# A change to a kernel

A Trainium2 kernel in Tile. Each change is traced through the code before it is run; then its result is given, and at the end why.

## The inputs

From the reference program:

~~~python
D_MODEL = 1024
BATCH = 1
SEQ = 512
DEPTH = 2
DEC_BATCH = 8
DEC_SEQ = 4
PAST_LEN = 4096
PAGE_SIZE = 128
N_MIXERS = 2
N_CONV_LAYERS = (DEPTH + 1) // 2
N_RET_LAYERS = DEPTH // 2
CONV_WIDTH = 3
N_HEADS = 4
QK_DIM = D_MODEL
HEAD_DK = QK_DIM // N_HEADS
V_DIM = 2 * D_MODEL
HEAD_DV = V_DIM // N_HEADS
RET_IN = 2 * QK_DIM + 2 * V_DIM
CHUNK = 128
D_FF = -(-8 * D_MODEL // (3 * 256)) * 256
RMS_EPS = 1e-6
GN_EPS = 1e-6
ROPE_BASE = 10000.0
kernel_name = "hybrid_shortconv_retention_decode_step"
_drawn_inputs = setup_inputs
def setup_inputs(seed: int = 0) -> dict:
    key = jax.random.key(seed)
    ks = jax.random.split(key, 16)
    nrm = jax.random.normal
    D = D_MODEL
    return {
        "x_prompt": nrm(ks[0], (BATCH, SEQ, D), jnp.float32),
        "x_sample": nrm(ks[1], (DEC_BATCH, DEC_SEQ, D), jnp.float32),
        "state_conv": nrm(ks[2], (N_CONV_LAYERS, DEC_BATCH, CONV_WIDTH - 1, D), jnp.float32),
        "state_ret": 0.5 * nrm(ks[3], (N_RET_LAYERS, DEC_BATCH, N_HEADS, HEAD_DK, HEAD_DV), jnp.float32),
        "norm_mix": 1.0 + 0.02 * nrm(ks[4], (DEPTH, D), jnp.float32),
        "norm_ffn": 1.0 + 0.02 * nrm(ks[5], (DEPTH, D), jnp.float32),
        "conv_w_in": nrm(ks[6], (N_CONV_LAYERS, D, 3 * D), jnp.float32) * D ** -0.5,
        "conv_w": nrm(ks[7], (N_CONV_LAYERS, CONV_WIDTH, D), jnp.float32) * CONV_WIDTH ** -0.5,
        "conv_w_out": nrm(ks[8], (N_CONV_LAYERS, D, D), jnp.float32) * D ** -0.5,
        "ret_w_in": nrm(ks[9], (N_RET_LAYERS, D, RET_IN), jnp.float32) * D ** -0.5,
        "ret_gn": 1.0 + 0.02 * nrm(ks[10], (N_RET_LAYERS, V_DIM), jnp.float32),
        "ret_w_out": nrm(ks[11], (N_RET_LAYERS, V_DIM, D), jnp.float32) * V_DIM ** -0.5,
        "ffn_w_gate": nrm(ks[12], (DEPTH, D, D_FF), jnp.float32) * D ** -0.5,
        "ffn_w_up": nrm(ks[13], (DEPTH, D, D_FF), jnp.float32) * D ** -0.5,
        "ffn_w_down": nrm(ks[14], (DEPTH, D_FF, D), jnp.float32) * D_FF ** -0.5,
        "final_norm": 1.0 + 0.02 * nrm(ks[15], (D,), jnp.float32),
    }
def setup_inputs(seed=0):
    import zlib
    import numpy as np
    out = dict(_drawn_inputs(seed))
    spreads = {}
    factors = {'norm_ffn': 3.157, 'ret_gn': 7.439, 'final_norm': 2.848}
    for name, (base, spread) in spreads.items():
        noise = np.random.default_rng([zlib.crc32(name.encode()), seed]).standard_normal(out[name].shape)
        drawn = base * np.exp(spread * noise) if base else spread * noise
        out[name] = __import__('jax').numpy.asarray(drawn.astype(out[name].dtype))
    for name, factor in factors.items():
        out[name] = (out[name] * factor).astype(out[name].dtype)
    return out
~~~

## The kernel

This version passes the check below.

~~~python
from contextlib import ExitStack
import concourse.bass as bass
import concourse.tile as tile
from concourse import mybir
from concourse._compat import with_exitstack
F32 = mybir.dt.float32
F32R = mybir.dt.float32r
AF = mybir.ActivationFunctionType
ALU = mybir.AluOpType
P = 128
D = 1024
KT = D // P
SEQ = 512
NB = 8
DS = 4
NS = NB * DS
T = SEQ + NS
HT = T // 2
NH = 4
DV = 512
FF = 2816
FJ = FF // P
HJ = FJ // 2
PAST = 4096
EPS = 1e-6
NCONST = 512 + 32 + 2 + P + P + 8
NVEC = 80
def _gamma(h):
    return 1.0 - 2.0 ** (-5.0 - h)
@with_exitstack
def hybrid_decode_kernel(ctx: ExitStack, tc: tile.TileContext, a: dict, o: dict):
    nc = tc.nc
    const = ctx.enter_context(tc.tile_pool(name="const", bufs=1))
    resid = ctx.enter_context(tc.tile_pool(name="resid", bufs=1))
    wts = ctx.enter_context(tc.tile_pool(name="wts", bufs=3))
    ps = ctx.enter_context(tc.tile_pool(name="ps", bufs=4, space=bass.MemoryType.PSUM))
    uid = [0]
    def nm(s):
        uid[0] += 1
        return f"{s}_{uid[0]}"
    def psum():
        return ps.tile([P, 2, 512], F32, tag="mm", name=nm("mm"))
    cb = const.tile([P, NCONST], F32, tag="cb", name="cb")
    mask_p = cb[:, 0:512]
    mask_s = cb[:, 512:544]
    mask_r = cb[:, 544:546]
    ident = cb[:, 546 : 546 + P]
    mean_w = cb[:, 674 : 674 + P]
    vec = const.tile([P, NVEC], F32, tag="vec", name="vec")
    eps_t = const.tile([P, 1], F32, tag="eps", name="eps_t")
    nc.vector.memset(eps_t, EPS)
    def g_mix(layer, kt):
        return vec[:, layer * KT + kt : layer * KT + kt + 1]
    def g_ffn(layer, kt):
        return vec[:, 16 + layer * KT + kt : 16 + layer * KT + kt + 1]
    def w_cv(j, kt):
        return vec[:, 32 + j * KT + kt : 32 + j * KT + kt + 1]
    def g_ret(i):
        return vec[:, 56 + i : 57 + i]
    def g_fin(kt):
        return vec[:, 72 + kt : 73 + kt]
    x = [resid.tile([P, T], F32, tag=f"x{k}", name=f"x{k}") for k in range(KT)]
    xh = [resid.tile([P, T], F32R, tag=f"xh{k}", name=f"xh{k}") for k in range(KT)]
    xl = [resid.tile([P, T], F32R, tag=f"xl{k}", name=f"xl{k}") for k in range(KT)]
    sqacc = resid.tile([P, T], F32, tag="sqacc", name="sqacc")
    R = resid.tile([P, 2, HT], F32, tag="R", name="R")
    def load_piece(src, n):
        w = wts.tile([P, n], F32, tag="w", name=nm("w"))
        nc.sync.dma_start(w, src)
        wh = wts.tile([P, n], F32R, tag="wh", name=nm("wh"))
        wl = wts.tile([P, n], F32R, tag="wl", name=nm("wl"))
        nc.scalar.activation(wh, w, AF.Copy)
        nc.vector.tensor_sub(wl, w, wh.bitcast(F32))
        return wh, wl
    def mm3(out, lh, ll, rh, rl, start, stop):
        nc.tensor.matmul(out, lh, rh, start=start, stop=False)
        nc.tensor.matmul(out, lh, rl, start=False, stop=False)
        nc.tensor.matmul(out, ll, rh, start=False, stop=stop)
    def project(pt, wh, wl, off, ah, al, first=True, last=True):
        n = len(ah)
        for k in range(n):
            c = slice(off + k * P, off + (k + 1) * P)
            for i, (w, act) in enumerate(((wh, ah), (wh, al), (wl, ah))):
                for hf in range(2):
                    nc.tensor.matmul(
                        pt[:, hf, :HT],
                        w[:, c],
                        act[k][:, hf * HT : (hf + 1) * HT],
                        start=(first and k == 0 and i == 0),
                        stop=(last and k == n - 1 and i == 2),
                    )
    def halves(t):
        return t.rearrange("p (a b) -> p a b", a=2)
    def split(dh, dl, src):
        nc.scalar.activation(dh, src, AF.Copy)
        nc.vector.tensor_sub(dl, src, dh.bitcast(F32))
    def split_x(kt, gain):
        nc.scalar.activation(xh[kt], x[kt], AF.Copy, scale=gain)
        nc.vector.scalar_tensor_tensor(
            xl[kt], x[kt], gain, xh[kt].bitcast(F32), op0=ALU.mult, op1=ALU.subtract
        )
    def square_sum(kt, pool):
        if kt == 0:
            nc.gpsimd.tensor_tensor(sqacc, x[kt], x[kt], op=ALU.mult)
        else:
            sq = pool.tile([P, T], F32, tag="sq", name=nm("sq"))
            nc.gpsimd.tensor_tensor(sq, x[kt], x[kt], op=ALU.mult)
            nc.gpsimd.tensor_tensor(sqacc, sqacc, sq, op=ALU.add)
    def rms_scale():
        pt = psum()
        for hf in range(2):
            nc.tensor.matmul(
                pt[:, hf, :HT], mean_w, sqacc[:, hf * HT : (hf + 1) * HT], start=True, stop=True
            )
        nc.scalar.activation(R, pt[:, :, :HT], AF.Sqrt, bias=eps_t)
        nc.vector.reciprocal(R, R)
    def residual(kt, pt):
        nc.vector.tensor_add(halves(x[kt]), halves(x[kt]), pt[:, :, :HT])
    for kt in range(KT):
        nc.scalar.dma_start(x[kt], a["xT"][kt])
        if kt == 0:
            nc.scalar.dma_start(vec, a["vec"])
    nc.scalar.dma_start(cb, a["cb"])
    with ExitStack() as c0:
        tp = c0.enter_context(tc.tile_pool(name="cv", bufs=2))
        one = c0.enter_context(tc.tile_pool(name="cv1", bufs=1))
        fs = one.tile([P, KT, NB, 6], F32, tag="fs", name="fs")
        cs = one.tile([P, KT, 18], F32, tag="cs", name="cs")
        R2 = one.tile([P, 2, HT], F32, tag="R2", name="R2")
        yh = [one.tile([P, T], F32R, tag=f"yh{k}", name=f"yh{k}") for k in range(KT)]
        yl = [one.tile([P, T], F32R, tag=f"yl{k}", name=f"yl{k}") for k in range(KT)]
        st = one.tile([P, KT, NB, 2], F32, tag="st", name="st")
        nc.scalar.dma_start(st, a["st"])
        nc.gpsimd.tensor_copy(fs[:, :, :, 0:2], st)
        for kt in range(KT):
            split_x(kt, g_mix(0, kt))
            square_sum(kt, tp)
        for f in range(KT):
            pts = []
            for j in range(3):
                wh, wl = load_piece(a["cvin"][3 * f + j], KT * P)
                pt = psum()
                project(pt, wh, wl, 0, xh, xl)
                pts.append(pt)
                if f == 0 and j == 0:
                    rms_scale()
                    nc.vector.tensor_mul(R2, R, R)
            pb, pc, ph = pts
            bR = tp.tile([P, 2, HT], F32, tag="bR", name=nm("bR"))
            nc.vector.tensor_mul(bR, pb[:, :, :HT], R)
            cR = tp.tile([P, 2, HT], F32, tag="cR", name=nm("cR"))
            nc.vector.tensor_mul(cR, pc[:, :, :HT], R2)
            u = tp.tile([P, 2 + T], F32, tag="u", name=nm("u"))
            nc.gpsimd.memset(u[:, 0:2], 0.0)
            nc.vector.tensor_mul(halves(u[:, 2:]), cR, ph[:, :, :HT])
            nc.gpsimd.tensor_copy(
                fs[:, f, :, 2:6], u[:, 2 + SEQ :].rearrange("p (b s) -> p b s", b=NB)
            )
            y = tp.tile([P, T], F32, tag="y", name=nm("y"))
            ys = y[:, SEQ:].rearrange("p (b s) -> p b s", b=NB)
            nc.scalar.activation(y[:, :SEQ], u[:, 0:SEQ], AF.Copy, scale=w_cv(0, f))
            nc.vector.tensor_scalar_mul(ys, fs[:, f, :, 0:4], w_cv(0, f))
            for j in (1, 2):
                nc.vector.scalar_tensor_tensor(
                    y[:, :SEQ], u[:, j : j + SEQ], w_cv(j, f), y[:, :SEQ], op0=ALU.mult, op1=ALU.add
                )
                nc.vector.scalar_tensor_tensor(
                    ys, fs[:, f, :, j : j + 4], w_cv(j, f), ys, op0=ALU.mult, op1=ALU.add
                )
            nc.gpsimd.tensor_copy(cs[:, f, 0:2], u[:, SEQ : SEQ + 2])
            nc.gpsimd.tensor_copy(
                cs[:, f, 2:18].rearrange("p (b s) -> p b s", b=NB), fs[:, f, :, 4:6]
            )
            by = tp.tile([P, T], F32, tag="by", name=nm("by"))
            nc.vector.tensor_mul(by, y, bR.rearrange("p a b -> p (a b)"))
            split(yh[f], yl[f], by)
        nc.gpsimd.dma_start(o["conv"], cs)
        for n in range(KT):
            wh, wl = load_piece(a["cvout"][n], KT * P)
            pt = psum()
            project(pt, wh, wl, 0, yh, yl)
            residual(n, pt)
            split_x(n, g_ffn(0, n))
            square_sum(n, tp)
    def ffn(layer, next_gain):
        with ExitStack() as c1:
            tp = c1.enter_context(tc.tile_pool(name=f"ff{layer}", bufs=2))
            one = c1.enter_context(tc.tile_pool(name=f"ffh{layer}", bufs=1))
            hh = [one.tile([P, T], F32R, tag=f"hh{j}", name=nm("hh")) for j in range(HJ)]
            hl = [one.tile([P, T], F32R, tag=f"hl{j}", name=nm("hl")) for j in range(HJ)]
            for half in range(2):
                for jj in range(HJ):
                    j = half * HJ + jj
                    pts = []
                    for q in range(2):
                        wh, wl = load_piece(a["ffgu"][layer, 2 * j + q], KT * P)
                        pt = psum()
                        project(pt, wh, wl, 0, xh, xl)
                        pts.append(pt)
                        if j == 0 and q == 0:
                            rms_scale()
                    g = tp.tile([P, 2, HT], F32, tag="g", name=nm("g"))
                    nc.vector.tensor_mul(g, pts[0][:, :, :HT], R)
                    nc.scalar.activation(g, g, AF.Silu)
                    up = tp.tile([P, 2, HT], F32, tag="up", name=nm("up"))
                    nc.vector.tensor_mul(up, pts[1][:, :, :HT], R)
                    nc.gpsimd.tensor_tensor(up, up, g, op=ALU.mult)
                    split(hh[jj], hl[jj], up.rearrange("p a b -> p (a b)"))
                for n in range(KT):
                    src = a["ffdn"][layer, half * KT + n]
                    pt = psum()
                    wh, wl = load_piece(src[:, : 6 * P], 6 * P)
                    project(pt, wh, wl, 0, hh[:6], hl[:6], True, False)
                    wh, wl = load_piece(src[:, 6 * P :], 5 * P)
                    project(pt, wh, wl, 0, hh[6:], hl[6:], False, True)
                    residual(n, pt)
                    if half == 1:
                        if next_gain is not None:
                            split_x(n, next_gain(n))
                        square_sum(n, tp)
    ffn(0, lambda kt: g_mix(1, kt))
    with ExitStack() as c2:
        tp = c2.enter_context(tc.tile_pool(name="rt", bufs=2))
        one = c2.enter_context(tc.tile_pool(name="rt1", bufs=1))
        sp = c2.enter_context(tc.tile_pool(name="st", bufs=4))
        cos = one.tile([P, T], F32, tag="cos", name="cos")
        sin = one.tile([P, T], F32, tag="sin", name="sin")
        nc.sync.dma_start(cos, a["rope"][0])
        nc.sync.dma_start(sin, a["rope"][1])
        xsAB = one.tile([P, KT, P], F32R, tag="xsAB", name="xsAB")
        sqs = one.tile([P, P], F32, tag="sqs", name="sqs")
        kp = one.tile([P, 2, P], F32, tag="kp", name="kp")
        qm = one.tile([P, 2, 4, 2, 8], F32, tag="qm", name="qm")
        scp = one.tile([P, P], F32, tag="scp", name="scp")
        nc.gpsimd.memset(xsAB.bitcast(F32), 0.0)
        for z in (sqs, kp, qm, scp):
            nc.gpsimd.memset(z, 0.0)
        def padded(t, where):
            return t.rearrange("p (g c) -> p g c", g=4)[:, :, 8 * where : 8 * where + 8]
        def grouped(t):
            return t.rearrange("p (g c) -> p g c", g=4)
        for kt in range(KT):
            nc.scalar.activation(padded(xsAB[:, kt, :], 0), grouped(xh[kt][:, SEQ:].bitcast(F32)), AF.Copy)
            nc.scalar.activation(padded(xsAB[:, kt, :], 1), grouped(xl[kt][:, SEQ:].bitcast(F32)), AF.Copy)
        rN = one.tile([P, 5], F32, tag="rN", name="rN")
        def token_scale():
            for w in range(2):
                nc.vector.tensor_copy(padded(sqs, w), grouped(sqacc[:, SEQ:]))
            pt = psum()
            for tt in range(5):
                lhs = sqs if tt == 4 else sqacc[:, tt * P : (tt + 1) * P]
                nc.tensor.matmul(pt[:, 0, tt : tt + 1], lhs, mean_w[:, 0:1], start=True, stop=True)
            nc.scalar.activation(rN, pt[:, 0, 0:5], AF.Sqrt, bias=eps_t)
            nc.vector.reciprocal(rN, rN)
        rms_scale()
        token_scale()
        for h in range(NH):
            gam4 = _gamma(h) ** 4
            gt = tp.tile([P, 2, T], F32, tag="gt", name=nm("gt"), bufs=1)
            nc.sync.dma_start(gt, a["gtab"][h])
            nc.vector.tensor_mul(halves(gt[:, 0, :]), halves(gt[:, 0, :]), R)
            nc.vector.tensor_mul(halves(gt[:, 1, :]), halves(gt[:, 1, :]), R)
            rot = []
            qk = []
            for which in range(2):
                r = tp.tile([P, 2, T], F32, tag=f"rot{which}", name=nm("rot"), bufs=1)
                for dt in range(2):
                    wh, wl = load_piece(a["rtqk"][h, which * 2 + dt], KT * P)
                    pt = psum()
                    project(pt, wh, wl, 0, xh, xl)
                    nc.vector.tensor_mul(halves(r[:, dt, :]), pt[:, :, :HT], halves(gt[:, which, :]))
                t0 = tp.tile([P, T], F32, tag="rt0", name=nm("rt0"), bufs=1)
                t1 = tp.tile([P, T], F32, tag="rt1", name=nm("rt1"), bufs=1)
                nc.vector.tensor_mul(t1, r[:, 0, :], sin)
                nc.vector.tensor_mul(r[:, 0, :], r[:, 0, :], cos)
                nc.gpsimd.tensor_tensor(t0, r[:, 1, :], sin, op=ALU.mult)
                nc.gpsimd.tensor_tensor(r[:, 1, :], r[:, 1, :], cos, op=ALU.mult)
                nc.vector.tensor_sub(r[:, 0, :], r[:, 0, :], t0)
                nc.vector.tensor_add(r[:, 1, :], r[:, 1, :], t1)
                th = tp.tile([P, 2, SEQ], F32R, tag=f"qkh{which}", name=nm("qkh"), bufs=1)
                tl = tp.tile([P, 2, SEQ], F32R, tag=f"qkl{which}", name=nm("qkl"), bufs=1)
                split(th, tl, r[:, :, :SEQ])
                qk.append((th, tl))
                rot.append(r)
            qrot, krot = rot
            (qh, ql), (kh, kl) = qk
            for dt in range(2):
                qsrc = qrot[:, dt, SEQ:].rearrange("p (g r s) -> p g r s", g=4, r=2)
                for r in range(2):
                    nc.vector.tensor_scalar_mul(
                        qm[:, dt, :, r, 4 * r : 4 * r + 4], qsrc[:, :, r, :], gam4
                    )
                for w in range(2):
                    nc.gpsimd.tensor_copy(padded(kp[:, dt, :], w), grouped(krot[:, dt, SEQ:]))
            pv = [psum(), psum()]
            pvs = psum()
            for c in range(4):
                wh, wl = load_piece(a["rtv"][h, c], 2 * DV)
                for k2 in range(2):
                    kt = 2 * c + k2
                    cw = slice(k2 * DV, (k2 + 1) * DV)
                    for tt in range(4):
                        ts_ = slice(tt * P, (tt + 1) * P)
                        out = pv[tt // 2][:, tt % 2, :]
                        nc.tensor.matmul(out, xh[kt][:, ts_], wh[:, cw], start=(kt == 0), stop=False)
                        nc.tensor.matmul(out, xh[kt][:, ts_], wl[:, cw], start=False, stop=False)
                        nc.tensor.matmul(out, xl[kt][:, ts_], wh[:, cw], start=False, stop=(kt == KT - 1))
                    out = pvs[:, 0, :]
                    nc.tensor.matmul(out, xsAB[:, kt, :], wh[:, cw], start=(kt == 0), stop=False)
                    nc.tensor.matmul(out, xsAB[:, kt, :], wl[:, cw], start=False, stop=(kt == KT - 1))
            vh = tp.tile([P, 4, DV], F32R, tag="vyh", name=nm("vh"), bufs=1)
            vl = tp.tile([P, 4, DV], F32R, tag="vyl", name=nm("vl"), bufs=1)
            for tt in range(4):
                src = pv[tt // 2][:, tt % 2, :]
                nc.scalar.activation(vh[:, tt, :], src, AF.Copy, scale=rN[:, tt : tt + 1])
                nc.vector.scalar_tensor_tensor(
                    vl[:, tt, :], src, rN[:, tt : tt + 1], vh[:, tt, :].bitcast(F32),
                    op0=ALU.mult, op1=ALU.subtract,
                )
            vs = tp.tile([P, DV], F32, tag="vs", name=nm("vs"), bufs=1)
            nc.scalar.activation(vs, pvs[:, 0, :], AF.Copy, scale=rN[:, 4:5])
            pt = psum()
            for jt in range(4):
                for dt in range(2):
                    nc.tensor.transpose(
                        pt[:, jt // 2, (jt % 2) * 256 + dt * P : (jt % 2) * 256 + (dt + 1) * P],
                        krot[:, dt, jt * P : (jt + 1) * P], ident,
                    )
            knh = tp.tile([P, 2, 512], F32R, tag="skh", name=nm("knh"), bufs=1)
            knl = tp.tile([P, 2, 512], F32R, tag="skl", name=nm("knl"), bufs=1)
            nc.scalar.activation(knh, pt, AF.Copy)
            nc.vector.tensor_sub(knl, pt, knh.bitcast(F32))
            pt = psum()
            for dt in range(2):
                nc.tensor.transpose(pt[:, 0, dt * P : (dt + 1) * P], kp[:, dt, :], ident)
            kns = tp.tile([P, 2, 2 * P], F32, tag="kns", name=nm("kns"), bufs=1)
            for r in range(2):
                nc.vector.tensor_scalar_mul(kns[:, r, :], pt[:, 0, 0 : 2 * P], mask_r[:, r : r + 1])
            pt = psum()
            for dt in range(2):
                for jt in range(4):
                    c = slice((jt % 2) * 256 + dt * P, (jt % 2) * 256 + (dt + 1) * P)
                    mm3(
                        pt[:, dt, :], knh[:, jt // 2, c], knl[:, jt // 2, c],
                        vh[:, jt, :], vl[:, jt, :], jt == 0, jt == 3,
                    )
            so = sp.tile([P, 2, DV], F32, tag="S", name=nm("so"))
            nc.scalar.activation(so, pt, AF.Copy)
            nc.gpsimd.dma_start(o["retp"][h], so)
            gate = tp.tile([P, 4, T], F32, tag="gate", name=nm("gate"), bufs=1)
            for n in range(4):
                wh, wl = load_piece(a["rtg"][h, n], KT * P)
                pt = psum()
                project(pt, wh, wl, 0, xh, xl)
                g = halves(gate[:, n, :])
                nc.vector.tensor_mul(g, pt[:, :, :HT], R)
                nc.scalar.activation(g, g, AF.Silu)
                nc.gpsimd.tensor_scalar_mul(g, g, g_ret(h * 4 + n))
            shh = tp.tile([P, 1280], F32R, tag="skh", name=nm("sh"), bufs=1)
            sll = tp.tile([P, 1280], F32R, tag="skl", name=nm("sl"), bufs=1)
            sh, sl = [], []
            at = 0
            for jt in range(4):
                n = SEQ - jt * P
                pt = psum()
                js = slice(jt * P, (jt + 1) * P)
                for dt in range(2):
                    mm3(
                        pt[:, 0, :n], kh[:, dt, js], kl[:, dt, js],
                        qh[:, dt, jt * P :], ql[:, dt, jt * P :], dt == 0, dt == 1,
                    )
                sf = tp.tile([P, n], F32, tag="sf", name=nm("sf"), bufs=1)
                nc.vector.tensor_mul(sf, pt[:, 0, :n], mask_p[:, :n])
                th, tl = shh[:, at : at + n], sll[:, at : at + n]
                split(th, tl, sf)
                sh.append(th)
                sl.append(tl)
                at += n
            def normalized(src):
                bst = tp.tile([P, 6], F32, tag="bst", name=nm("bst"))
                mv = tp.tile([P, 2], F32, tag="mv", name=nm("mv"))
                rs = tp.tile([P, 1], F32, tag="rs", name=nm("rs"))
                nc.vector.bn_stats(bst, src)
                nc.vector.bn_aggr(mv, bst)
                nc.scalar.activation(rs, mv[:, 1:2], AF.Sqrt, bias=eps_t)
                nc.vector.reciprocal(rs, rs)
                yn = tp.tile([P, DV], F32, tag="yn", name=nm("yn"), bufs=2)
                nc.vector.tensor_scalar(yn, src, mv[:, 0:1], rs, op0=ALU.subtract, op1=ALU.mult)
                return yn
            for it in range(4):
                pt = psum()
                for jt in range(it + 1):
                    c = slice((it - jt) * P, (it - jt + 1) * P)
                    mm3(
                        pt[:, 0, :], sh[jt][:, c], sl[jt][:, c], vh[:, jt, :], vl[:, jt, :],
                        jt == 0, jt == it,
                    )
                yn = normalized(pt[:, 0, :])
                for n in range(4):
                    nc.tensor.transpose(pt[:, 1, n * P : (n + 1) * P], yn[:, n * P : (n + 1) * P], ident)
                gs = gate[:, :, it * P : (it + 1) * P]
                nc.vector.tensor_mul(gs, gs, pt[:, 1, :].rearrange("p (n t) -> p n t", n=4))
            pt = psum()
            for dt in range(2):
                nc.tensor.matmul(
                    pt[:, 0, :NS], kp[:, dt, :], qrot[:, dt, SEQ:], start=(dt == 0), stop=(dt == 1)
                )
            nc.vector.tensor_mul(
                scp.rearrange("p (g c) -> p g c", g=4)[:, :, 0:8], grouped(pt[:, 0, :NS]), grouped(mask_s)
            )
            po = psum()
            nc.tensor.matmul(po[:, 0, :], scp, vs, start=True, stop=False, skip_group_check=True)
            for r in range(2):
                Sg = []
                for g in range(4):
                    s = sp.tile([P, 2, DV], F32, tag="S", name=nm("S"))
                    nc.sync.dma_start(s, a["rets"][2 * g + r, h])
                    Sg.append(s)
                for dt in range(2):
                    for g in range(4):
                        nc.tensor.matmul(
                            po[32 * g : 32 * g + 8, 0, :], qm[:, dt, g, r, :], Sg[g][:, dt, :],
                            start=False, stop=(r == 1 and dt == 1), skip_group_check=True,
                        )
                    pu = [psum(), psum()]
                    for g in range(4):
                        gs = slice(32 * g, 32 * g + 32)
                        nc.tensor.matmul(
                            pu[g // 2][:, g % 2, :], kns[gs, r, dt * P : (dt + 1) * P], vs[gs, :],
                            start=True, stop=True,
                        )
                    for g in range(4):
                        nc.vector.scalar_tensor_tensor(
                            Sg[g][:, dt, :], Sg[g][:, dt, :], gam4, pu[g // 2][:, g % 2, :],
                            op0=ALU.mult, op1=ALU.add,
                        )
                for g in range(4):
                    nc.gpsimd.dma_start(o["rets"][2 * g + r, h], Sg[g])
            yns = normalized(po[:, 0, :])
            for n in range(4):
                nc.tensor.transpose(po[:, 1, n * P : (n + 1) * P], yns[:, n * P : (n + 1) * P], ident)
            gs = gate[:, :, SEQ:].rearrange("p n (g c) -> p n g c", g=4)
            nc.vector.tensor_mul(
                gs, gs, po[:, 1, :].rearrange("p (n g c) -> p n g c", n=4, g=4)[:, :, :, 0:8]
            )
            yhh = tp.tile([P, 4, T], F32R, tag="vyh", name=nm("yh"), bufs=1)
            yll = tp.tile([P, 4, T], F32R, tag="vyl", name=nm("yl"), bufs=1)
            yh = [yhh[:, n, :] for n in range(4)]
            yl = [yll[:, n, :] for n in range(4)]
            for n in range(4):
                split(yh[n], yl[n], gate[:, n, :])
            for n2 in range(4):
                wh, wl = load_piece(a["rtout"][h, n2], 2 * 4 * P)
                for n in range(2):
                    pt = psum()
                    project(pt, wh, wl, n * 4 * P, yh, yl)
                    kt = 2 * n2 + n
                    residual(kt, pt)
        for kt in range(KT):
            split_x(kt, g_ffn(1, kt))
            square_sum(kt, tp)
    ffn(1, None)
    with ExitStack() as c3:
        tp = c3.enter_context(tc.tile_pool(name="fin", bufs=3))
        rms_scale()
        for kt in range(KT):
            y = tp.tile([P, T], F32, tag="y", name=nm("y"))
            nc.vector.scalar_tensor_tensor(
                y, x[kt], g_fin(kt), R.rearrange("p a b -> p (a b)"), op0=ALU.mult, op1=ALU.mult
            )
            nc.sync.dma_start(o["yT"][kt], y)
def _tables(np):
    half = P
    inv = np.power(np.float32(10000.0), -np.arange(half, dtype=np.float32) / np.float32(half)).astype(np.float32)
    pos = np.concatenate([np.arange(SEQ), np.tile(PAST + np.arange(DS), NB)]).astype(np.float32)
    ang = (inv[:, None] * pos[None, :]).astype(np.float32).astype(np.float64)
    rope = np.stack([np.cos(ang), np.sin(ang)]).astype(np.float32)
    tp, ts = np.arange(SEQ), np.tile(np.arange(DS), NB)
    gtab = np.zeros((NH, 2, T))
    for h in range(NH):
        g = _gamma(h)
        gtab[h, 0] = np.concatenate([g ** (tp - (SEQ - 1.0)), g ** (ts - (DS - 1.0))])
        gtab[h, 1] = np.concatenate([g ** (SEQ - 1.0 - tp), g ** (DS - 1.0 - ts)]) / 16.0
    gtab = np.ascontiguousarray(np.broadcast_to(gtab[:, None], (NH, P, 2, T))).astype(np.float32)
    cb = np.zeros((P, NCONST), np.float32)
    j = np.arange(P)
    cb[:, 0:512] = np.arange(512)[None, :] >= j[:, None]
    i = np.arange(NS)
    jg, jr, js = j // 32, (j % 8) // 4, j % 4
    used = (j % 32) < 16
    ig, ir, is_ = i // 8, (i % 8) // 4, i % 4
    cb[:, 512:544] = (
        used[:, None] & (jg[:, None] == ig[None]) & (jr[:, None] == ir[None]) & (js[:, None] <= is_[None])
    )
    for r in range(2):
        cb[:, 544 + r] = used & (jr == r)
    cb[:, 546 : 546 + P] = np.eye(P)
    cb[:, 674 : 674 + P] = 1.0 / D
    return rope, gtab, cb
def kernel(**inputs):
    import numpy as np
    import concourse.bacc as _bacc
    import concourse.tile as _tile
    from concourse import mybir as _mybir
    from concourse.bass_utils import run_bass_kernel_spmd as _run
    w = {k: np.asarray(v) for k, v in inputs.items()}
    def pieces(m, kt):
        k, n = m.shape
        return m.reshape(kt, P, n // P, P).transpose(2, 1, 0, 3).reshape(n // P, P, kt * P)
    def tiles(v):
        return v.reshape(-1, P).T
    xs = np.concatenate([w["x_prompt"].reshape(SEQ, D), w["x_sample"].reshape(NS, D)])
    rope, gtab, cb = _tables(np)
    cvin = pieces(w["conv_w_in"][0], KT).reshape(3, KT, P, D).transpose(1, 0, 2, 3).reshape(3 * KT, P, D)
    gu = np.stack(
        [
            np.stack([pieces(w["ffn_w_gate"][l], KT), pieces(w["ffn_w_up"][l], KT)], axis=1).reshape(2 * FJ, P, D)
            for l in range(2)
        ]
    )
    dn = np.stack(
        [
            np.concatenate([pieces(w["ffn_w_down"][l][s * HJ * P : (s + 1) * HJ * P], HJ) for s in range(2)])
            for l in range(2)
        ]
    )
    rin = w["ret_w_in"][0]
    q = pieces(rin[:, 0:1024], KT).reshape(NH, 2, P, D)
    k = pieces(rin[:, 1024:2048], KT).reshape(NH, 2, P, D)
    rtv = rin[:, 2048:4096].reshape(4, 2, P, NH, DV).transpose(3, 0, 2, 1, 4).reshape(NH, 4, P, 2 * DV)
    rtg = pieces(rin[:, 4096:6144], KT).reshape(NH, 4, P, D)
    rout = np.stack(
        [pieces(w["ret_w_out"][0][h * DV : (h + 1) * DV], 4) for h in range(NH)]
    ).reshape(NH, 4, 2, P, 512).transpose(0, 1, 3, 2, 4).reshape(NH, 4, P, 1024)
    vec = np.concatenate(
        [
            tiles(w["norm_mix"]), tiles(w["norm_ffn"]), tiles(w["conv_w"][0]), tiles(w["ret_gn"][0]),
            tiles(w["final_norm"]),
        ],
        axis=1,
    )
    st = w["state_conv"][0].reshape(NB, 2, KT, P).transpose(3, 2, 0, 1)
    rets = w["state_ret"][0].reshape(NB, NH, 2, P, DV).transpose(0, 1, 3, 2, 4)
    ins = {
        "xT": xs.T.reshape(KT, P, T), "vec": vec, "cb": cb, "st": st, "cvin": cvin,
        "cvout": pieces(w["conv_w_out"][0], KT), "ffgu": gu, "ffdn": dn, "rope": rope, "gtab": gtab,
        "rtqk": np.concatenate([q, k], axis=1), "rtv": rtv, "rtg": rtg, "rtout": rout, "rets": rets,
    }
    outs = {
        "yT": (KT, P, T), "conv": (P, KT, 18), "retp": (NH, P, 2, DV), "rets": (NB, NH, P, 2, DV),
    }
    nc = _bacc.Bacc("TRN2", target_bir_lowering=False, num_devices=1)
    f32 = _mybir.dt.float32
    arrays, a, o = {}, {}, {}
    for name, v in ins.items():
        v = np.ascontiguousarray(v)
        arrays[f"in_{name}_dram"] = v
        a[name] = nc.dram_tensor(f"in_{name}_dram", v.shape, f32, kind="ExternalInput").ap()
    for name, shape in outs.items():
        o[name] = nc.dram_tensor(f"out_{name}_dram", shape, f32, kind="ExternalOutput").ap()
    with _tile.TileContext(nc) as tc:
        hybrid_decode_kernel(tc, a, o)
    r = _run(nc, [arrays], core_ids=[0])
    got = {name: r.results[0][f"out_{name}_dram"] for name in outs}
    y = got["yT"].reshape(D, T).T
    conv = got["conv"].transpose(2, 1, 0).reshape(18, D)
    retp = got["retp"].transpose(0, 2, 1, 3).reshape(1, 1, NH, 256, DV)
    rets_o = got["rets"].transpose(0, 1, 3, 2, 4).reshape(1, NB, NH, 256, DV)
    return (
        np.ascontiguousarray(y[:SEQ]).reshape(1, SEQ, D),
        np.ascontiguousarray(y[SEQ:]).reshape(NB, DS, D),
        np.ascontiguousarray(conv[:2]).reshape(1, 1, 2, D),
        np.ascontiguousarray(conv[2:]).reshape(1, NB, 2, D),
        np.ascontiguousarray(retp),
        np.ascontiguousarray(rets_o),
    )
~~~

## The check

Each version is built for the chip and then run in the instruction-level simulator with its race detector on. The run must end, and the outputs must be finite and agree with the reference within bounds. A version can fail by a data race, a semaphore race, a deadlock, NaN or inf, wrong values, a read of memory that it has not written, or a refusal by the build. The simulator fills memory that was never written with NaN and refuses most reads of bytes that still belong to an earlier tile. Tile gives a tile its slot at its first write; tiles of one tag take their slots in the order in which the code first writes them, while other ready work may be reordered; a deadlock over slots is found when the kernel is built.

## Change 1, to the kernel above

~~~diff
--- before.py
+++ after.py
@@ -23,7 +23,7 @@
 HJ = FJ // 2
 PAST = 4096
 EPS = 1e-6
-NCONST = 512 + 32 + 2 + P + P + 8
+NCONST = 512 + 32 + 2 * P + 4 * P + 2
 NVEC = 80
 def _gamma(h):
     return 1.0 - 2.0 ** (-5.0 - h)
@@ -43,12 +43,14 @@
     cb = const.tile([P, NCONST], F32, tag="cb", name="cb")
     mask_p = cb[:, 0:512]
     mask_s = cb[:, 512:544]
-    mask_r = cb[:, 544:546]
-    ident = cb[:, 546 : 546 + P]
-    mean_w = cb[:, 674 : 674 + P]
+    ident = cb[:, 544 : 544 + P]
+    mean_w = cb[:, 672 : 672 + P]
+    mask_r = cb[:, 1312:1314]
     vec = const.tile([P, NVEC], F32, tag="vec", name="vec")
-    eps_t = const.tile([P, 1], F32, tag="eps", name="eps_t")
-    nc.vector.memset(eps_t, EPS)
+    ones = const.tile([P, P], F32, tag="ones", name="ones")
+    nc.vector.memset(ones, 1.0)
+    expo = const.tile([P, 8], F32, tag="expo", name="expo")
+    nc.vector.memset(expo, -0.5)
     def g_mix(layer, kt):
         return vec[:, layer * KT + kt : layer * KT + kt + 1]
     def g_ffn(layer, kt):
@@ -63,7 +65,9 @@
     xh = [resid.tile([P, T], F32R, tag=f"xh{k}", name=f"xh{k}") for k in range(KT)]
     xl = [resid.tile([P, T], F32R, tag=f"xl{k}", name=f"xl{k}") for k in range(KT)]
     sqacc = resid.tile([P, T], F32, tag="sqacc", name="sqacc")
+    sqlast = resid.tile([P, T], F32, tag="sqlast", name="sqlast")
     R = resid.tile([P, 2, HT], F32, tag="R", name="R")
+    rN = resid.tile([P, 6], F32, tag="rN", name="rN")
     def load_piece(src, n):
         w = wts.tile([P, n], F32, tag="w", name=nm("w"))
         nc.sync.dma_start(w, src)
@@ -99,21 +103,40 @@
         nc.vector.scalar_tensor_tensor(
             xl[kt], x[kt], gain, xh[kt].bitcast(F32), op0=ALU.mult, op1=ALU.subtract
         )
-    def square_sum(kt, pool):
+    def square_sum(kt, pool, tag="sq", bufs=2):
         if kt == 0:
-            nc.gpsimd.tensor_tensor(sqacc, x[kt], x[kt], op=ALU.mult)
+            nc.scalar.activation(sqacc, x[kt], AF.Square)
+        elif kt == KT - 1:
+            nc.scalar.activation(sqlast, x[kt], AF.Square)
         else:
-            sq = pool.tile([P, T], F32, tag="sq", name=nm("sq"))
-            nc.gpsimd.tensor_tensor(sq, x[kt], x[kt], op=ALU.mult)
+            sq = pool.tile([P, T], F32, tag=tag, name=nm("sq"), bufs=bufs)
+            nc.scalar.activation(sq, x[kt], AF.Square)
             nc.gpsimd.tensor_tensor(sqacc, sqacc, sq, op=ALU.add)
-    def rms_scale():
+    def rsqrt(out, var, n):
+        nc.vector.tensor_scalar_add(out, var, EPS)
+        nc.gpsimd.tensor_tensor(out, out, expo[: out.shape[0], :n], op=ALU.pow)
+    def rms_scale(sample=False):
+        pt = psum()
+        cols = [slice(tt * P, (tt + 1) * P) for tt in range(4)] + [slice(T - P, T), slice(SEQ, T)]
+        for tt in range(6 if sample else 5):
+            for w, sq in enumerate((sqacc, sqlast)):
+                lhs = sq[:, cols[tt]]
+                nc.tensor.matmul(
+                    pt[: lhs.shape[1], 0, tt : tt + 1], lhs, mean_w[:, 0:1], start=(w == 0), stop=(w == 1)
+                )
+        rsqrt(rN[:, :5], pt[:, 0, :5], 5)
+        if sample:
+            rsqrt(rN[:NS, 5:6], pt[:NS, 0, 5:6], 1)
+        diag = sqlast
+        for tt in range(4):
+            nc.vector.tensor_scalar_mul(diag[:, tt * P : (tt + 1) * P], ident, rN[:, tt : tt + 1])
+        nc.vector.tensor_scalar_mul(diag[:, SEQ:], ident[:, P - NS :], rN[:, 4:5])
         pt = psum()
         for hf in range(2):
             nc.tensor.matmul(
-                pt[:, hf, :HT], mean_w, sqacc[:, hf * HT : (hf + 1) * HT], start=True, stop=True
+                pt[:, hf, :HT], ones, diag[:, hf * HT : (hf + 1) * HT], start=True, stop=True
             )
-        nc.scalar.activation(R, pt[:, :, :HT], AF.Sqrt, bias=eps_t)
-        nc.vector.reciprocal(R, R)
+        nc.scalar.activation(R, pt[:, :, :HT], AF.Copy)
     def residual(kt, pt):
         nc.vector.tensor_add(halves(x[kt]), halves(x[kt]), pt[:, :, :HT])
     for kt in range(KT):
@@ -142,7 +165,7 @@
                 pt = psum()
                 project(pt, wh, wl, 0, xh, xl)
                 pts.append(pt)
-                if f == 0 and j == 0:
+                if f == 0 and j == 1:
                     rms_scale()
                     nc.vector.tensor_mul(R2, R, R)
             pb, pc, ph = pts
@@ -197,7 +220,7 @@
                         pt = psum()
                         project(pt, wh, wl, 0, xh, xl)
                         pts.append(pt)
-                        if j == 0 and q == 0:
+                        if j == 0 and q == 1:
                             rms_scale()
                     g = tp.tile([P, 2, HT], F32, tag="g", name=nm("g"))
                     nc.vector.tensor_mul(g, pts[0][:, :, :HT], R)
@@ -222,38 +245,23 @@
     with ExitStack() as c2:
         tp = c2.enter_context(tc.tile_pool(name="rt", bufs=2))
         one = c2.enter_context(tc.tile_pool(name="rt1", bufs=1))
-        sp = c2.enter_context(tc.tile_pool(name="st", bufs=4))
+        sp = c2.enter_context(tc.tile_pool(name="st", bufs=8))
         cos = one.tile([P, T], F32, tag="cos", name="cos")
         sin = one.tile([P, T], F32, tag="sin", name="sin")
         nc.sync.dma_start(cos, a["rope"][0])
         nc.sync.dma_start(sin, a["rope"][1])
-        xsAB = one.tile([P, KT, P], F32R, tag="xsAB", name="xsAB")
-        sqs = one.tile([P, P], F32, tag="sqs", name="sqs")
-        kp = one.tile([P, 2, P], F32, tag="kp", name="kp")
         qm = one.tile([P, 2, 4, 2, 8], F32, tag="qm", name="qm")
-        scp = one.tile([P, P], F32, tag="scp", name="scp")
-        nc.gpsimd.memset(xsAB.bitcast(F32), 0.0)
-        for z in (sqs, kp, qm, scp):
-            nc.gpsimd.memset(z, 0.0)
-        def padded(t, where):
-            return t.rearrange("p (g c) -> p g c", g=4)[:, :, 8 * where : 8 * where + 8]
+        scp = one.tile([P, P], F32R, tag="scp", name="scp")
+        nc.gpsimd.memset(scp.bitcast(F32), 0.0)
+        nc.gpsimd.memset(qm, 0.0)
+        places = one.tile([NS, 4, P], F32R, tag="places", name="places")
+        nc.vector.tensor_copy(places, cb[:NS, 800 : 800 + 4 * P].rearrange("p (w c) -> p w c", w=4))
         def grouped(t):
             return t.rearrange("p (g c) -> p g c", g=4)
-        for kt in range(KT):
-            nc.scalar.activation(padded(xsAB[:, kt, :], 0), grouped(xh[kt][:, SEQ:].bitcast(F32)), AF.Copy)
-            nc.scalar.activation(padded(xsAB[:, kt, :], 1), grouped(xl[kt][:, SEQ:].bitcast(F32)), AF.Copy)
-        rN = one.tile([P, 5], F32, tag="rN", name="rN")
-        def token_scale():
-            for w in range(2):
-                nc.vector.tensor_copy(padded(sqs, w), grouped(sqacc[:, SEQ:]))
-            pt = psum()
-            for tt in range(5):
-                lhs = sqs if tt == 4 else sqacc[:, tt * P : (tt + 1) * P]
-                nc.tensor.matmul(pt[:, 0, tt : tt + 1], lhs, mean_w[:, 0:1], start=True, stop=True)
-            nc.scalar.activation(rN, pt[:, 0, 0:5], AF.Sqrt, bias=eps_t)
-            nc.vector.reciprocal(rN, rN)
-        rms_scale()
-        token_scale()
+        def placed(out, hi, lo, w):
+            nc.tensor.matmul(out, places[:, 2 * w, :], hi, start=True, stop=False)
+            nc.tensor.matmul(out, places[:, 2 * w + 1, :], lo, start=False, stop=True)
+        rms_scale(True)
         for h in range(NH):
             gam4 = _gamma(h) ** 4
             gt = tp.tile([P, 2, T], F32, tag="gt", name=nm("gt"), bufs=1)
@@ -290,8 +298,6 @@
                     nc.vector.tensor_scalar_mul(
                         qm[:, dt, :, r, 4 * r : 4 * r + 4], qsrc[:, :, r, :], gam4
                     )
-                for w in range(2):
-                    nc.gpsimd.tensor_copy(padded(kp[:, dt, :], w), grouped(krot[:, dt, SEQ:]))
             pv = [psum(), psum()]
             pvs = psum()
             for c in range(4):
@@ -305,9 +311,10 @@
                         nc.tensor.matmul(out, xh[kt][:, ts_], wh[:, cw], start=(kt == 0), stop=False)
                         nc.tensor.matmul(out, xh[kt][:, ts_], wl[:, cw], start=False, stop=False)
                         nc.tensor.matmul(out, xl[kt][:, ts_], wh[:, cw], start=False, stop=(kt == KT - 1))
-                    out = pvs[:, 0, :]
-                    nc.tensor.matmul(out, xsAB[:, kt, :], wh[:, cw], start=(kt == 0), stop=False)
-                    nc.tensor.matmul(out, xsAB[:, kt, :], wl[:, cw], start=False, stop=(kt == KT - 1))
+                    out = pvs[:NS, 0, :]
+                    nc.tensor.matmul(out, xh[kt][:, SEQ:], wh[:, cw], start=(kt == 0), stop=False)
+                    nc.tensor.matmul(out, xh[kt][:, SEQ:], wl[:, cw], start=False, stop=False)
+                    nc.tensor.matmul(out, xl[kt][:, SEQ:], wh[:, cw], start=False, stop=(kt == KT - 1))
             vh = tp.tile([P, 4, DV], F32R, tag="vyh", name=nm("vh"), bufs=1)
             vl = tp.tile([P, 4, DV], F32R, tag="vyl", name=nm("vl"), bufs=1)
             for tt in range(4):
@@ -317,8 +324,12 @@
                     vl[:, tt, :], src, rN[:, tt : tt + 1], vh[:, tt, :].bitcast(F32),
                     op0=ALU.mult, op1=ALU.subtract,
                 )
-            vs = tp.tile([P, DV], F32, tag="vs", name=nm("vs"), bufs=1)
-            nc.scalar.activation(vs, pvs[:, 0, :], AF.Copy, scale=rN[:, 4:5])
+            v2 = tp.tile([NS, 2, DV], F32R, tag="v2", name=nm("v2"), bufs=1)
+            nc.scalar.activation(v2[:, 0, :], pvs[:NS, 0, :], AF.Copy, scale=rN[:NS, 5:6])
+            nc.vector.scalar_tensor_tensor(
+                v2[:, 1, :], pvs[:NS, 0, :], rN[:NS, 5:6], v2[:, 0, :].bitcast(F32),
+                op0=ALU.mult, op1=ALU.subtract,
+            )
             pt = psum()
             for jt in range(4):
                 for dt in range(2):
@@ -332,10 +343,17 @@
             nc.vector.tensor_sub(knl, pt, knh.bitcast(F32))
             pt = psum()
             for dt in range(2):
-                nc.tensor.transpose(pt[:, 0, dt * P : (dt + 1) * P], kp[:, dt, :], ident)
-            kns = tp.tile([P, 2, 2 * P], F32, tag="kns", name=nm("kns"), bufs=1)
+                nc.tensor.transpose(pt[:NS, 0, dt * P : (dt + 1) * P], krot[:, dt, SEQ:], ident)
+            k2 = tp.tile([NS, 2, 2 * P], F32R, tag="k2", name=nm("k2"), bufs=1)
+            split(k2[:, 0, :], k2[:, 1, :], pt[:NS, 0, : 2 * P])
+            pt = psum()
+            placed(pt[:, 0, :], v2[:, 0, :], v2[:, 1, :], 0)
+            placed(pt[:, 1, : 2 * P], k2[:, 0, :], k2[:, 1, :], 1)
+            vs = tp.tile([P, DV], F32R, tag="vs", name=nm("vs"), bufs=1)
+            nc.scalar.activation(vs, pt[:, 0, :], AF.Copy)
+            kns = tp.tile([P, 2, 2 * P], F32R, tag="kns", name=nm("kns"), bufs=1)
             for r in range(2):
-                nc.vector.tensor_scalar_mul(kns[:, r, :], pt[:, 0, 0 : 2 * P], mask_r[:, r : r + 1])
+                nc.vector.tensor_scalar_mul(kns[:, r, :], pt[:, 1, : 2 * P], mask_r[:, r : r + 1])
             pt = psum()
             for dt in range(2):
                 for jt in range(4):
@@ -344,9 +362,10 @@
                         pt[:, dt, :], knh[:, jt // 2, c], knl[:, jt // 2, c],
                         vh[:, jt, :], vl[:, jt, :], jt == 0, jt == 3,
                     )
-            so = sp.tile([P, 2, DV], F32, tag="S", name=nm("so"))
-            nc.scalar.activation(so, pt, AF.Copy)
-            nc.gpsimd.dma_start(o["retp"][h], so)
+            for dt in range(2):
+                so = sp.tile([P, DV], F32, tag="S", name=nm("so"))
+                nc.scalar.activation(so, pt[:, dt, :], AF.Copy)
+                nc.gpsimd.dma_start(o["retp"][h, dt], so)
             gate = tp.tile([P, 4, T], F32, tag="gate", name=nm("gate"), bufs=1)
             for n in range(4):
                 wh, wl = load_piece(a["rtg"][h, n], KT * P)
@@ -382,8 +401,7 @@
                 rs = tp.tile([P, 1], F32, tag="rs", name=nm("rs"))
                 nc.vector.bn_stats(bst, src)
                 nc.vector.bn_aggr(mv, bst)
-                nc.scalar.activation(rs, mv[:, 1:2], AF.Sqrt, bias=eps_t)
-                nc.vector.reciprocal(rs, rs)
+                rsqrt(rs, mv[:, 1:2], 1)
                 yn = tp.tile([P, DV], F32, tag="yn", name=nm("yn"), bufs=2)
                 nc.vector.tensor_scalar(yn, src, mv[:, 0:1], rs, op0=ALU.subtract, op1=ALU.mult)
                 return yn
@@ -403,23 +421,26 @@
             pt = psum()
             for dt in range(2):
                 nc.tensor.matmul(
-                    pt[:, 0, :NS], kp[:, dt, :], qrot[:, dt, SEQ:], start=(dt == 0), stop=(dt == 1)
+                    pt[:NS, 0, :NS], krot[:, dt, SEQ:], qrot[:, dt, SEQ:], start=(dt == 0), stop=(dt == 1)
                 )
-            nc.vector.tensor_mul(
-                scp.rearrange("p (g c) -> p g c", g=4)[:, :, 0:8], grouped(pt[:, 0, :NS]), grouped(mask_s)
-            )
+            ss = tp.tile([NS, NS], F32, tag="ss", name=nm("ss"), bufs=1)
+            nc.vector.tensor_mul(ss, pt[:NS, 0, :NS], mask_s[:NS])
+            s2 = tp.tile([NS, 2, NS], F32R, tag="s2", name=nm("s2"), bufs=1)
+            split(s2[:, 0, :], s2[:, 1, :], ss)
+            placed(pt[:, 1, :NS], s2[:, 0, :], s2[:, 1, :], 1)
+            nc.scalar.activation(grouped(scp)[:, :, 0:8], grouped(pt[:, 1, :NS]), AF.Copy)
             po = psum()
             nc.tensor.matmul(po[:, 0, :], scp, vs, start=True, stop=False, skip_group_check=True)
             for r in range(2):
-                Sg = []
-                for g in range(4):
-                    s = sp.tile([P, 2, DV], F32, tag="S", name=nm("S"))
-                    nc.sync.dma_start(s, a["rets"][2 * g + r, h])
-                    Sg.append(s)
                 for dt in range(2):
+                    Sg = []
+                    for g in range(4):
+                        s = sp.tile([P, DV], F32, tag="S", name=nm("S"))
+                        nc.sync.dma_start(s, a["rets"][2 * g + r, h, dt])
+                        Sg.append(s)
                     for g in range(4):
                         nc.tensor.matmul(
-                            po[32 * g : 32 * g + 8, 0, :], qm[:, dt, g, r, :], Sg[g][:, dt, :],
+                            po[32 * g : 32 * g + 8, 0, :], qm[:, dt, g, r, :], Sg[g],
                             start=False, stop=(r == 1 and dt == 1), skip_group_check=True,
                         )
                     pu = [psum(), psum()]
@@ -431,11 +452,9 @@
                         )
                     for g in range(4):
                         nc.vector.scalar_tensor_tensor(
-                            Sg[g][:, dt, :], Sg[g][:, dt, :], gam4, pu[g // 2][:, g % 2, :],
-                            op0=ALU.mult, op1=ALU.add,
+                            Sg[g], Sg[g], gam4, pu[g // 2][:, g % 2, :], op0=ALU.mult, op1=ALU.add
                         )
-                for g in range(4):
-                    nc.gpsimd.dma_start(o["rets"][2 * g + r, h], Sg[g])
+                        nc.gpsimd.dma_start(o["rets"][2 * g + r, h, dt], Sg[g])
             yns = normalized(po[:, 0, :])
             for n in range(4):
                 nc.tensor.transpose(po[:, 1, n * P : (n + 1) * P], yns[:, n * P : (n + 1) * P], ident)
@@ -458,7 +477,7 @@
                     residual(kt, pt)
         for kt in range(KT):
             split_x(kt, g_ffn(1, kt))
-            square_sum(kt, tp)
+            square_sum(kt, tp, f"rt{kt % 2}", 1)
     ffn(1, None)
     with ExitStack() as c3:
         tp = c3.enter_context(tc.tile_pool(name="fin", bufs=3))
@@ -485,17 +504,16 @@
     cb = np.zeros((P, NCONST), np.float32)
     j = np.arange(P)
     cb[:, 0:512] = np.arange(512)[None, :] >= j[:, None]
-    i = np.arange(NS)
-    jg, jr, js = j // 32, (j % 8) // 4, j % 4
-    used = (j % 32) < 16
-    ig, ir, is_ = i // 8, (i % 8) // 4, i % 4
-    cb[:, 512:544] = (
-        used[:, None] & (jg[:, None] == ig[None]) & (jr[:, None] == ir[None]) & (js[:, None] <= is_[None])
-    )
+    n = np.arange(NS)
+    cb[:NS, 512:544] = (n[:, None] // DS == n[None] // DS) & (n[:, None] <= n[None])
+    cb[:, 544 : 544 + P] = np.eye(P)
+    cb[:, 672 : 672 + P] = 1.0 / D
+    here = (n[:, None] // 8 == j[None] // 32) & (n[:, None] % 8 == j[None] % 8)
+    place = (j[None] % 32) // 8
+    for w, at in enumerate(((0, 2), (1,), (0, 1), (2,))):
+        cb[:NS, 800 + w * P : 800 + (w + 1) * P] = here & np.isin(place, at)
     for r in range(2):
-        cb[:, 544 + r] = used & (jr == r)
-    cb[:, 546 : 546 + P] = np.eye(P)
-    cb[:, 674 : 674 + P] = 1.0 / D
+        cb[:, 1312 + r] = (j % 8) // 4 == r
     return rope, gtab, cb
 def kernel(**inputs):
     import numpy as np
@@ -540,14 +558,14 @@
         axis=1,
     )
     st = w["state_conv"][0].reshape(NB, 2, KT, P).transpose(3, 2, 0, 1)
-    rets = w["state_ret"][0].reshape(NB, NH, 2, P, DV).transpose(0, 1, 3, 2, 4)
+    rets = w["state_ret"][0].reshape(NB, NH, 2, P, DV)
     ins = {
         "xT": xs.T.reshape(KT, P, T), "vec": vec, "cb": cb, "st": st, "cvin": cvin,
         "cvout": pieces(w["conv_w_out"][0], KT), "ffgu": gu, "ffdn": dn, "rope": rope, "gtab": gtab,
         "rtqk": np.concatenate([q, k], axis=1), "rtv": rtv, "rtg": rtg, "rtout": rout, "rets": rets,
     }
     outs = {
-        "yT": (KT, P, T), "conv": (P, KT, 18), "retp": (NH, P, 2, DV), "rets": (NB, NH, P, 2, DV),
+        "yT": (KT, P, T), "conv": (P, KT, 18), "retp": (NH, 2, P, DV), "rets": (NB, NH, 2, P, DV),
     }
     nc = _bacc.Bacc("TRN2", target_bir_lowering=False, num_devices=1)
     f32 = _mybir.dt.float32
@@ -564,8 +582,8 @@
     got = {name: r.results[0][f"out_{name}_dram"] for name in outs}
     y = got["yT"].reshape(D, T).T
     conv = got["conv"].transpose(2, 1, 0).reshape(18, D)
-    retp = got["retp"].transpose(0, 2, 1, 3).reshape(1, 1, NH, 256, DV)
-    rets_o = got["rets"].transpose(0, 1, 3, 2, 4).reshape(1, NB, NH, 256, DV)
+    retp = got["retp"].reshape(1, 1, NH, 256, DV)
+    rets_o = got["rets"].reshape(1, NB, NH, 256, DV)
     return (
         np.ascontiguousarray(y[:SEQ]).reshape(1, SEQ, D),
         np.ascontiguousarray(y[SEQ:]).reshape(NB, DS, D),
~~~

### Trace

1. Hunks in order.
   - `NCONST` and the slices of `cb` move.
   - `eps_t` goes; `ones`, `expo`, `sqlast` and a resident `rN` of 6 columns arrive.
   - `square_sum` squares on ScalarE, with the last tile going to `sqlast`.
   - `rsqrt` and a new `rms_scale` arrive (two PSUM tiles), called at `j == 1` / `q == 1`.
   - Retention: `sp` gets 8 half-size slots; `xsAB`, `sqs`, `kp`, `padded` and `token_scale` go; `places`, `placed`, `v2`, `k2`, `ss`, `s2` arrive; `vs`, `kns`, `scp` become F32R.
   - State is moved per `dt`; the final squares use tags `rt0`/`rt1`.
   - Host tables and the layouts of `rets` and `retp` follow.

2. Constants. `NCONST` = 512+32+256+512+2 = 1314. The regions are 0:512, 512:544, 544:672, 672:800, 800:1312 and 1312:1314, the same in `_tables` and in the slices. No old name survives: `eps_t` stood in three places, all rewritten, and `padded`, `kp`, `sqs` and `xsAB` have no use left.

3. Does `rms_scale` sum correctly? Squares of kt 0..6 land in `sqacc` and kt 7 in `sqlast`. Per column, `start=(w == 0), stop=(w == 1)` issues two adjacent matmuls. By the Trainium skill's PSUM page, a start clears the bank's written-bits but keeps data, so column 1's start leaves column 0's finished value intact, and w=1 adds because w=0 set that column's bit. Columns 0..3 cover tokens 0..511, column 4 tokens 416..543, column 5 tokens 512..543 on 32 partitions. `rsqrt` reads `[:, :5]` and `[:NS, 5:6]`, all written.

4. Does the broadcast land? `diag` columns 0..511 are `ident` scaled by `rN[:, tt]`. Columns 512..543 are `ident[:, 96:128]` times `rN[:, 4]`: column c holds row 96+c, which is token 416+96+c = 512+c. `ones` sums each column, so every partition receives the token's scale. `diag` is `sqlast` overwritten in full after the matmuls read it; Tile orders that write after the reads. The next writer of `sqlast` is a later `square_sum`, ordered the same way.

5. Is `rsqrt` legal? VectorE reads one PSUM input and writes SBUF. GpSimd then has only SBUF operands: `out` and `expo`, memset to -0.5 over 8 columns, with n at most 5. The argument is a nonnegative mean or variance plus EPS, so the power is finite. Zero rows of `po` give 1e-6 to the -0.5, about 1000, times zero. Whether GpSimd takes `ALU.pow` in `tensor_tensor` the Trainium skill does not say; this remains a risk.

6. PSUM slots: four tiles of two banks. At conv f=0, pts[0] and pts[1] are live, then the column tile and the broadcast tile, four in all. Neither of the last two needs a later tile, so both release; j=2 then takes a freed slot, and `bR` frees pts[0]. In the FFN the count is likewise four. `R` is written before `g` reads it in trace order, and `R2` follows in conv. No cycle.

7. `places`: for token n, rows p with p//32 = n//8 and p%8 = n%8, at place (p%32)//8. w=0 puts hi at places 0 and 2 and lo at 1; w=1 puts hi at 0 and 1 and lo at 2; place 3 is zero. Products of a w=1 operand with a w=0 operand: hi·hi, hi·lo, lo·hi, 0. That is the three-term product. Token 13: group 1, p%8 = 5, rows 37, 45, 53. Each is multiplied by 1, so F32R values survive. The old `used` mask is covered by the zeros at place 3, and `mask_r` is `(j % 8) // 4 == r`.

8. `placed` writes all 128 partitions with start, then adds. `pt[:, 0, :]` and `pt[:, 1, :256]` lie in separate banks. Operands: K=32, both F32R, stationary 128 columns. `k2` comes from a transpose of a [128,32] slice to [32,128], twice, filling the 256 columns that `split` reads. `v2` reads `pvs[:NS]`, whose 24 matmuls begin with start at kt=0. All are written before reading; `split` and the v2 subtraction each have one PSUM input.

9. Scores. `krot` as stationary gives [32 keys, 32 queries], and the mask keeps the same batch with key ≤ query. After `placed(..., 1)`, `scp[p, 32g+c]` holds s[token(p), 8g+c]. The other columns of `scp` stay zero from the memset, written through an F32 bitcast before any head; heads rewrite only columns 0:8. `po` starts over 128 partitions, then the F32 matmuls add at `32*g`, M=8, where the bits are set.

10. Row tiles of `kns[gs]` by `vs[gs]`: g=0..3 write `pu[0]` banks 0 and 1, then `pu[1]` banks 0 and 1, all distinct, so no two row tiles share a bank.

11. State traffic. r=0, dt=0: four tiles in 8 slots, loaded from `a["rets"][2*g+r, h, dt]`, shape [128,512]. They are read by matmul, updated, stored. r=0, dt=1 takes the next four; r=1, dt=0 waits on stores that need nothing later. At h=3 the indices end at 7, 3, 1. The host reshapes [8,4,2,128,512] to [.,.,256,512]; `retp` is [4,2,128,512], equally direct.

12. Space in retention, bytes per partition with 32-byte rounding.
   - const: 5280+320+512+32 = 6144. resid: 24·2176 + 3·2176 + 32 = 58784. wts: 9·4096 = 36864. Together 101792.
   - rt1: 4352+512+512+2048 = 7424. st: 8·2048 = 16384.
   - rt: gt 4352, rot 8704, rt0/rt1 4352, qkh/qkl 16384, vyh/vyl 17408, v2 4096, vs 2048, skh/skl 10240, k2 2048, kns 2048, gate 8704, sf 2048, small 192, yn 4096, ss 128, s2 256: 87104.
   - Total 212704 against 208 KiB = 212992: 288 bytes remain. It fits by the SBUF page's figure, which is approximate. The tags `rt0`/`rt1` avoid 4352 more bytes, and their shape [P,T] matches the earlier users.

13. Other phases: FFN adds 47872+13056 to 101792, conv about 70 KiB, both far below. The final `square_sum` uses `rt0` for even kt and `rt1` for odd, one slot each; each square is consumed by the add on GpSimd before the slot is reused, so no wait closes a cycle.

14. Weighing. Arithmetic, bits, slots and layouts all close. Two open margins remain, both refusals of the build: 288 bytes of space, and `pow` on GpSimd. The riskiest new access is the reuse of `sqlast` as `diag`; it is closed by `diag = sqlast` being filled over all 544 columns after the matmuls of `for w, sq in enumerate((sqacc, sqlast))`. The forecast is a pass, with H as the alternative.

Verdict before the run: it passes the check (chance of passing: 80 in 100).

### Result

The version passed the check.

## Why change 1 passed

A near version was refused by the build:

~~~text
ValueError: Not enough space for pool "st" with 16 kb per partition, max_allocated=0 in MemoryType.SB. There was 11.875 kb per partition left
  Pool allocated at kernel.py:248
  line 580, in kernel: hybrid_decode_kernel(tc, a, o)
~~~

From that version to this one:

~~~diff
--- before.py
+++ after.py
@@ -104,5 +104,5 @@
             xl[kt], x[kt], gain, xh[kt].bitcast(F32), op0=ALU.mult, op1=ALU.subtract
         )
-    def square_sum(kt, pool):
+    def square_sum(kt, pool, tag="sq", bufs=2):
         if kt == 0:
             nc.scalar.activation(sqacc, x[kt], AF.Square)
@@ -110,5 +110,5 @@
             nc.scalar.activation(sqlast, x[kt], AF.Square)
         else:
-            sq = pool.tile([P, T], F32, tag="sq", name=nm("sq"))
+            sq = pool.tile([P, T], F32, tag=tag, name=nm("sq"), bufs=bufs)
             nc.scalar.activation(sq, x[kt], AF.Square)
             nc.gpsimd.tensor_tensor(sqacc, sqacc, sq, op=ALU.add)
@@ -478,5 +478,5 @@
         for kt in range(KT):
             split_x(kt, g_ffn(1, kt))
-            square_sum(kt, tp)
+            square_sum(kt, tp, f"rt{kt % 2}", 1)
     ffn(1, None)
     with ExitStack() as c3:
~~~

The tightest place is SBUF in the retention scope. The near version took its squares with `square_sum(kt, tp)`, so tag `sq` held two [P, T] F32 buffers in pool `rt`: 2 × 2176 = 4352 bytes per partition. The build refused pool `st`: it needs 16 KiB (8 slots of 2048 bytes) and 11.875 KiB, 12160 bytes, was left, 4224 short.

The passing line is `square_sum(kt, tp, f"rt{kt % 2}", 1)`. Tags `rt0` and `rt1` already exist there with the same [P, T] F32 shape and one buffer each, used by `t0` and `t1`, so the squares cost no space. The 4352 bytes come back: 16512 are free, `st` takes 16384, and 128 remain. Reuse is safe because the six squares (kt 1 to 6) alternate over the two slots, and each is freed by its add into `sqacc`.

The kernel before the change kept `sq` in that scope as well. What protected it was smaller other tiles: its printed shapes total about 209408 bytes, against the 212832 that the message implies.

The deciding rule is that all tags of open pools must fit the partition; the size comes from the message.

The trace in hindsight. Step 12 decided it, naming the 4352 bytes that `rt0`/`rt1` avoid. Its tile sum, 212704, recounts correctly, but "288 bytes remain" is false: the message implies 212832 usable bytes, so 128 remain, and the "288 bytes of space" of step 14 repeats the error. The 208 KiB on the SBUF page is approximate, as the step said. Step 13's "about 70 KiB" for conv is false: the printed shapes give 39616 + 26176 = 65792 bytes, about 64 KiB; the conclusion stands.

The pass settles both open doubts for the build: the space fits, and `ALU.pow` in the GpSimd `tensor_tensor` is accepted. Whether the chip runs it as simulated is not run. No step rested on left-out lines.

To carry over. When a change adds tiles to a nearly full scope, add up every tag of the open pools in bytes, and check whether a late temporary can take an existing tag of the same shape whose earlier tiles are finished.
